# A change to a kernel

A Trainium2 kernel in raw Bass. Each change is traced through the code before it is run; then its result is given, and at the end why.

## The inputs

From the reference program:

~~~python
D_MODEL = 1024
BATCH = 1
SEQ = 1024
DEPTH = 1
DEC_BATCH = 8
DEC_SEQ = 1
PAST_LEN = 4096
PAGE_SIZE = 128
R_HEADS = 8
R_HEAD = 64
D_R = R_HEADS * R_HEAD
W_LORA = 64
A_LORA = 64
D_SHIFT = 3 * D_R + W_LORA + A_LORA
RWKV_SPLITS = (D_R, 2 * D_R, 3 * D_R, 3 * D_R + W_LORA)
RWKV_GN_EPS = 64e-5
N_HEADS = 8
N_KV = 2
HEAD_DIM = 64
D_N = N_HEADS * HEAD_DIM
D_KV = N_KV * HEAD_DIM
CMP_LEN = 32
CMP_STRIDE = 16
CMP_RATIO = CMP_LEN // CMP_STRIDE
SEL_BLOCK = 64
SEL_RATIO = SEL_BLOCK // CMP_STRIDE
N_SELECT = 16
WINDOW = 512
Q_BLOCK = 128
N_BRANCH = 3
P_DIM = 256
NORM_EPS = 1e-6
IN_SIZES = (D_SHIFT, D_R, D_N, D_KV, D_KV, D_KV, D_KV, D_KV, D_KV, N_BRANCH * N_HEADS, D_N, 2 * D_MODEL)
IN_SPLITS = tuple(int(c) for c in np.cumsum(IN_SIZES)[:-1])
D_IN = sum(IN_SIZES)
kernel_name = 'hybrid_rwkv7_nsa_decode_step'
~~~

The reference program's inputs, by name, type and shape:

~~~text
x_prompt: float32 [1, 1024, 1024]
x_sample: float32 [8, 1, 1024]
cache_k_cmp: float32 [1, 320, 128, 2, 64]
cache_v_cmp: float32 [1, 320, 128, 2, 64]
cache_k_sel: float32 [1, 320, 128, 2, 64]
cache_v_sel: float32 [1, 320, 128, 2, 64]
cache_k_win: float32 [1, 8, 512, 2, 64]
cache_v_win: float32 [1, 8, 512, 2, 64]
state_wkv: float32 [1, 8, 8, 64, 64]
state_shift: float32 [1, 8, 1664]
page_table: int32 [8, 32]
p_prompt: float32 [1, 1, 1024, 256]
p_sample: float32 [1, 8, 1, 256]
norm_g: float32 [1, 1024]
w_in: float32 [1, 1024, 6040]
rwkv_mu: float32 [1, 1664]
rwkv_w0: float32 [1, 512]
rwkv_wB: float32 [1, 64, 512]
rwkv_a0: float32 [1, 512]
rwkv_aB: float32 [1, 64, 512]
rwkv_k_k: float32 [1, 512]
rwkv_k_a: float32 [1, 512]
rwkv_r_k: float32 [1, 8, 64]
rwkv_ln_w: float32 [1, 512]
rwkv_ln_b: float32 [1, 512]
cmp_w1: float32 [1, 2, 2, 16, 64, 64]
cmp_b1: float32 [1, 2, 64]
cmp_w2: float32 [1, 2, 64, 64]
proj_r: float32 [1, 512, 1024]
proj_n: float32 [1, 512, 1024]
w_out: float32 [1, 1024, 1024]
w_pe: float32 [1, 256, 1024]
pe_norm_g: float32 [1, 1024]
w_pg: float32 [1, 1024, 1024]
final_norm_g: float32 [1024]
~~~

## The kernel

This version passes the check below. Parts that the changes do not touch are left out, as marked.

~~~python
from contextlib import ExitStack
import concourse.bass as bass
from concourse import mybir
F32 = mybir.dt.float32
I32 = mybir.dt.int32
ALU = mybir.AluOpType
ACT = mybir.ActivationFunctionType
AX = mybir.AxisListType
P = 128
D = 1024
KC = D // P
NP = 1024
NB = 8
NT = NP // P
TT = NP + NB
CG = TT // 3
HD = 64
# ... lines 18 to 23 left out
KVW = 6 * 128 + 24
# ... lines 25 to 32 left out
V_NG, V_MU, V_W0, V_A0, V_KK, V_KA, V_RK, V_LW, V_LB, V_B1 = 0, 8, 21, 25, 29, 33, 37, 41, 45, 49
# ... lines 34 to 36 left out
class Order:
    def __init__(self, eng, sem):
        self.eng, self.sem, self.n = eng, sem, 0
    def __call__(self, ins):
        self.n += 1
        ins.then_inc(self.sem, 1)
        self.eng.wait_ge(self.sem, self.n)
        return ins
class Stage(ExitStack):
    def __init__(self, nc):
        super().__init__()
        self.nc, self.sems = nc, []
    def sem(self, name):
        self.sems.append(self.nc.alloc_semaphore(name))
        return self.sems[-1]
    def __exit__(self, *exc):
        done = super().__exit__(*exc)
        if self.sems and exc[0] is None:
            self.nc.clear_and_free_semaphores(self.sems)
            self.nc.all_engine_barrier()
        return done
class Stores:
    def __init__(self, sem):
        self.sem, self.n = sem, 0
# ... lines 61 to 65 left out
def bc(ap, axis, n):
    a = ap.unsqueeze(axis)
    shape = list(a.shape)
    shape[axis] = n
    return a.broadcast_to(shape)
def sample_step(nc, k, x, o, ctx):
# ... lines 72 to 91 stand in the diff
    def turn(pe):
        for a in range(6):
            last = nc.tensor.transpose(k.ps[0:4 * NB, 4 + a // 4, (a % 4) * P:(a % 4 + 1) * P],
                                       k.svT[:, a, :, :].rearrange("p b q -> p (b q)"), k.ident[:])
        last.then_inc(vt_ps, 1)
    def copy(act):
        act.wait_ge(vt_ps, 1)
        nc.scalar.activation(vt[:, 0:4, :], k.ps[0:4 * NB, 4, :].rearrange("p (a n) -> p a n", n=P), ACT.Copy).then_inc(vt_o, 1)
# ... lines 100 to 106 stand in the diff
        order = Order(dve, od)
        def over_v(a):
            return bc(v[:, a, :], 1, HD)
        def over_k(ap):
# ... lines 111 to 126 stand in the diff
        order(nc.vector.tensor_tensor(sq[:], out[:], out[:], ALU.mult))
        order(nc.vector.tensor_reduce(var[:], sq[:], AX.X, ALU.add))
        nc.vector.tensor_scalar(var[:], var[:], 1.0 / HD, GN_EPS, ALU.mult, ALU.add).then_inc(sqd, 1)
        dve.wait_ge(root, 1)
        order(nc.vector.reciprocal(var[:], var[:]))
        order(nc.vector.scalar_tensor_tensor(out=out[:], in0=out[:], scalar=var[:, 0:1], in1=lw[:], op0=ALU.mult,
# ... lines 133 to 138 stand in the diff
            src = k.ps[h, 6, 0:NR].rearrange("p (b t q) -> p q t b", b=NB, q=2)
            order(nc.vector.tensor_tensor(k.bon_s[h], src[:, q], k.bon_s[h], ALU.add))
        order(nc.vector.tensor_tensor(k.zgr[:, :, NP:TT], k.bon_s[:], k.zgr[:, :, NP:TT], ALU.mult))
    def root_(act):
        act.wait_ge(sqd, 1)
        nc.scalar.activation(var[:], var[:], ACT.Sqrt).then_inc(root, 1)
    def turn_back(pe):
        pe.wait_ge(dupd, 2)
# ... lines 147 to 164 stand in the diff
        def _(sp):
# ... lines 166 to 185 stand in the diff
                    u = 2 * i + h
                    if u >= 4:
                        pe.wait_ge(out_a, u - 3)
                    for c in range(KC):
                        if i == 0 and h == 0:
                            pe.wait_ge(in_w[c], 16)
# ... lines 192 to 218 stand in the diff
    r, c = p[:, None] % HD, np.arange(HD)[None, :]
    t = {"ident": np.eye(P), "ident2": (r == c), "upper1": (r < c) & (r // 2 == c // 2), "lower": c < r}
    t["level_mask"] = np.stack([(r // (2 * b) == c // (2 * b)) & (r // b % 2 == 1) & (c // b % 2 == 0)
                                for b in (1,) + LEVELS], 1)
    t["gmask"] = np.concatenate([r <= c, r < c], 1)
    t["chunk_mask"] = np.broadcast_to(np.arange(HT) % HD != 0, (P, HT))
    slopes = 2.0 ** (-np.arange(1, 9.0))
    dist = p[:, None] - (np.arange(W_SEL)[None] - (NP - P))
    sel = np.where(dist >= 0, dist, BIG)
    dist = p[:, None] - (np.arange(W_WIN)[None] - 512)
    win = np.where((dist >= 0) & (dist <= 512), dist, BIG)
    dist = p[:, None] - 16 * (np.arange(W_CMP)[None] - 8 * (NT - 1)) - 15.5
    cmp = np.where(dist >= 15.5, dist, BIG)
    t["dist"] = np.concatenate([sel, win, cmp], 1)
    head_slope = slopes[np.arange(NPAIR)[None] + 4 * (p[:, None] // HD)]
    t["q_scale"] = -HD ** -0.5 / head_slope
    t["q_unscale"] = head_slope
    t["seen"] = (p >= 31)[:, None]
    q, r = np.arange(NROW), np.arange(8.0)
    pages = np.arange(NPAGE)[:, None, None]
# ... lines 239 to 256 left out
PAGE_TABLES = ("page_of", "mod8")
# ... lines 258 to 260 left out
def project_input(nc, k, x, o):
    ring, w_ring = 4, 4
    order = ([(n, g) for g in range(3) for n in range(Z_FIRST)] + [(n, g) for n in range(Z_FIRST, ZT) for g in range(3)])
    place = {ng: u for u, ng in enumerate(order)}
    done_at = [1 + max(place[n, g] for g in range(3)) for n in range(ZT)]
    with Stage(nc) as ctx:
        def sb(name, shape):
            return ctx.enter_context(nc.sbuf_tensor(name, shape, F32))
        rows = sb("vec_rows", [NV, P])
        xt, sq = sb("x_tok", [P, NT + 1, D]), sb("x_sq", [P, D])
        ss, sd, eps = sb("x_ss", [P, NT + 1]), sb("x_sd", [P, NT + 1]), sb("x_eps", [P, 1])
# ... lines 272 to 280 left out
        squared, rooted, rs_done, normed, turned, out_a, out_v = (ctx.sem(n) for n in (
# ... lines 282 to 284 left out
        summed, copied = ctx.sem("z_summed"), ctx.sem("z_copied")
        saved, last_t, last_o = ctx.sem("z_saved"), ctx.sem("z_last_turned"), ctx.sem("z_last_copied")
        diffed, mixed, lora_in = ctx.sem("z_diffed"), ctx.sem("z_mixed"), ctx.sem("tanh_done")
        block = ctx.enter_context(nc.Block())
# ... lines 289 to 339 left out
        def _(pool):
            nc.gpsimd.memset(rows[:], 0.0).then_inc(zeroed, 1)
            nc.gpsimd.memset(k.ident[:], 0.0).then_inc(zeroed, 1)
            nc.gpsimd.memset(k.bdones[:], 0.0).then_inc(zeroed, 1)
            nc.gpsimd.memset(eps[:], NORM_EPS).then_inc(zeroed, 1)
            nc.gpsimd.memset(k.ones[:], 1.0).then_inc(zeroed, 1)
            pool.wait_ge(zeroed, 5)
            nc.gpsimd.affine_select(out=k.ident[:], in_=k.ident[:], compare_op=ALU.not_equal, fill=1.0, base=0,
                                    pattern=[[-1, P]], channel_multiplier=1).then_inc(eye_made, 1)
            pool.wait_ge(st_o, 1)
            for n, t in enumerate(Z_TILES):
                if n >= ring:
                    pool.wait_ge(mixed, n - ring + 1)
                pool.wait_ge(copied, done_at[n])
                s = d[:, n % ring, :]
                nc.gpsimd.tensor_scalar(s[:, 0:1], k.zT[:, t, 0:1], -1.0, None, ALU.mult).then_inc(diffed, 1)
                nc.gpsimd.tensor_tensor(s[:, 1:NP], k.zT[:, t, 0:NP - 1], k.zT[:, t, 1:NP], ALU.subtract).then_inc(diffed, 1)
                nc.gpsimd.tensor_tensor(s[:, NP:TT], st[:, t, :], k.zT[:, t, NP:TT], ALU.subtract).then_inc(diffed, 1)
        @block.tensor
        def _(pe):
            def turn(i):
                pe.wait_ge(normed, i + 1)
                m = tokens(i)
                for b in range(2):
                    if i > 2:
                        pe.wait_ge(out_v if b else out_a, 1 if i == 3 else i)
# ... lines 366 to 369 left out
                    last.then_inc(turned, 1)
            def product(u):
# ... lines 372 to 375 left out
                pe.wait_ge(out_a, last_tile + 1)
                pe.wait_ge(out_v, last_tile + 1)
                if u >= 6:
                    pe.wait_ge(copied, u - 5)
# ... lines 380 to 385 left out
            nc.tensor.transpose(k.ps[:, 0, 0:NV], rows[:], k.ident[0:NV, 0:NV]).then_inc(vec_t, 1)
# ... lines 387 to 389 left out
            for u in range(len(order)):
# ... lines 391 to 393 left out
                if u == NT:
                    pe.wait_ge(in_st, 16)
                    pe.wait_ge(out_v, NT + 1)
# ... lines 397 to 493 left out
NU = 2 * NPAIR
# ... lines 495 to 507 left out
    for first, width in side_columns(i // 3)[i % 3]:
# ... lines 509 to 518 left out
    before = early + sum(SIDE_FIRST) + (m - 1) * sum(SIDE_SLOTS)
    n = before + sum((SIDE_LAST if m == NU else SIDE_SLOTS)[:slot])
    return SIDE_TOTAL if m == NU and slot == len(SIDE_LAST) else n
def rwkv_prompt(nc, k, x, o):
    with Stage(nc) as ctx:
        w, s = Named(), Named()
        def sb(name, shape):
            return ctx.enter_context(nc.sbuf_tensor(name, shape, F32))
# ... lines 527 to 537 left out
        w.V, w.B, w.K = (sb(f"rw_{n}", [P, 2, 4, HD]) for n in ("V", "B", "K"))
        w.X, w.XT, w.T1 = (sb(f"rw_{n}", [P, 8, HD]) for n in ("X", "XT", "T1"))
# ... lines 540 to 548 left out
        (s.sgw, s.sga, s.ksqd, s.eid, s.end, s.endsd, s.exd, s.sqd, s.rnroot, s.rsroot) = (ctx.sem(f"rw_{n}_done") for n in (
            "sig_w", "sig_a", "k_squared", "ei", "en", "ends", "ex", "o_squared", "k_root", "o_root"))
        (s.a_out, s.v_out, s.b_out, s.k_out, s.y_out, s.xt_out, s.wq_out, s.o_out, s.side_out) = (
            ctx.sem(f"rw_{n}_out") for n in ("a", "v", "b", "k", "y", "xt", "wq", "o", "side"))
# ... lines 553 to 560 left out
        block = ctx.enter_context(nc.Block())
# ... lines 562 to 589 left out
        def _(sp):
            w_rows = x.w_in[0].rearrange("(c p) n -> p c n", p=P)
            for i in range(2, SIDE_TILES):
                sp.wait_ge(s.side, 3 * (i - 1))
                load_side(sp, w.side, k.in_side, w_rows, i)
            sp.wait_ge(s.st_out, NPAIR)
            k.stores(sp.dma_start(o.p_wkv[0, 0].rearrange("h v n -> v h n"), k.wkv[:]))
            k.stores.wait(sp)
# ... lines 598 to 887 left out
        def _(act):
            copied = [0]
# ... lines 890 to 947 left out
            def turned(dst, bank):
# ... lines 949 to 1085 left out
        def _(dve):
# ... lines 1087 to 1131 left out
            def centre(m):
# ... lines 1133 to 1135 left out
                nc.vector.tensor_tensor(w.xc[:], w.oT[:, m % 2, :], k.ps[:, 5, :], ALU.subtract).then_inc(s.cent, 1)
# ... lines 1137 to 1195 left out
            for m in range(NU):
# ... lines 1197 to 1214 left out
                nc.vector.tensor_tensor(w.XT[:], gu[:, :, 1, :], bc(k.tab["upper1"][:], 1, 8), ALU.mult).then_inc(s.xu, 1)
# ... lines 1216 to 1220 left out
                nc.vector.tensor_tensor(w.X[:], w.X[:], idb, ALU.add).then_inc(s.x_out, 1)
# ... lines 1222 to 1292 left out
                                          ).then_inc(s.st_out, 1)
                if m + 2 < NU:
                    k_scale(m + 2)
            centre(NU - 1)
            var_eps(NU - 1)
            o_recip(NU - 1)
# ... lines 1299 to 1360 stand in the diff
        for kv in range(2):
            for u in range(2):
                sp.dma_start(w1[half * HD:(half + 1) * HD, kv, :, u, :],
                             x.cmp_w1[0, kv, u].rearrange("j d e -> d j e")).then_inc(sem, 16)
                n += 1
    sp.dma_start(w2[:], x.cmp_w2[0].rearrange("k e f -> e k f")).then_inc(sem, 16)
# ... lines 1367 to 1415 stand in the diff
class PromptPlan:
    def __init__(self):
        self.N = 4 * NT
        self.steps, self.last_step = [], []
        for n in range(self.N):
            i = AT_ORDER[n % NT]
            full, rest = [], []
            for br, w in ((1, self.width(n, 1)), (2, self.width(n, 2)), (0, NCMP)):
                for lo in range(0, w, 512):
                    part = (n, br, lo, min(512, w - lo), lo + 512 >= w)
                    (full if part[3] == 512 else rest).append(part)
            packed = []
            for part in rest:
# ... lines 1429 to 1467 left out
        for (n, br, g), m in self.freed.items():
            first = min(s for s, parts in enumerate(self.steps) for part in parts if part[0] == n and part[1] == br)
            assert m is None or where["T", self.last_piece[m]] < where["S", first], (n, br, g, m)
    def turns(self, s, queue, waiting, ready):
# ... lines 1472 to 1475 left out
        self.events += [("V", pc) for pc in waiting] + [("T", pc) for pc in now]
# ... lines 1477 to 1499 left out
def attend_prompt(nc, k, x, o):
    plan = PromptPlan()
    NPT = AT_SLOTS
    with Stage(nc) as ctx:
        def sb(name, shape):
            return ctx.enter_context(nc.sbuf_tensor(name, shape, F32))
# ... lines 1506 to 1509 left out
        scored, masked, expd, capped, coef, scaled, pt_ps, pt_a, pt_v, pvd, gatedo = (ctx.sem(n) for n in (
# ... lines 1511 to 1513 left out
        block = ctx.enter_context(nc.Block())
# ... lines 1515 to 1530 left out
        def _(sp):
            sp.dma_start(k.xn_dram, k.xnT[:]).then_inc(xn_out, 16)
            w1 = k.cw1[:].rearrange("p a j u e -> p (a j u e)").rearrange("p (j d u e) -> p j d u e", j=16, d=2, u=2)
            assert load_block_weights(sp, x, w1, 0, in_w1) == BLOCK_DMAS
            store_tokens(sp, k, x, o)
            k.stores.wait(sp)
            sp.wait_ge(xn_out, 16)
            sp.wait_ge(in_w1, 16 * BLOCK_DMAS)
        @block.tensor
        def _(pe):
# ... lines 1541 to 1553 left out
            def turn(pc):
# ... lines 1555 to 1563 left out
                last.then_inc(pt_ps, 1)
# ... lines 1565 to 1585 left out
        def copied(pc):
# ... lines 1587 to 1618 left out
        def _(dve):
            exped = [0]
            def mask(s):
                dve.wait_ge(scored, s + 1)
                at = 0
                for n, br, lo, w, final in plan.steps[s]:
# ... lines 1625 to 1627 left out
                    dist = k.dist_sel if br == 1 else k.dist_near
# ... lines 1629 to 1672 left out
        def _(pool):
            for n in range(plan.N):
                j, i = n // NT, AT_ORDER[n % NT]
                pool.wait_ge(coef, n + 1)
                for br in (1, 2, 0):
                    for g in range(2):
                        at, gate = column(n, br, g), 8 * br + 4 * g + j
                        every = region(n, br, g, 0, plan.width(n, br))
                        nc.gpsimd.tensor_scalar(every, every, ls[:, at:at + 1], k.gates[:, i, gate:gate + 1], ALU.mult,
                                                ALU.mult).then_inc(scaled, 1)
CHUNK_TABLES = ("cmp_bias",)
LATER_TABLES = ("dup8", "slot_no", "block_pos", "slot_of", "own_row", "win_bias", "unit_of")
NPAGE = 32
PAST = 4096
NSLOT = 15
NROW = NSLOT * 8
# ... lines 1689 to 1700 left out
def compress_sample(nc, k, x):
    ring, units = 4, [(kv, q) for kv in range(2) for q in range(NB // 2)]
    with Stage(nc) as ctx:
        def sb(name, shape, dt=F32):
            return ctx.enter_context(nc.sbuf_tensor(name, shape, dt))
        w1 = [k.cw1[:].rearrange("p a j u e -> p (a j u e)").rearrange("p (j d u e) -> p j d u e", j=16, d=2, u=2),
              sb("cmp_w1v", [P, 16, 2, 2, HD])]
        w2 = k.cw2
# ... lines 1709 to 1713 left out
        first, hid = sb("s_first", [HD, 1 + 4 * 256]), sb("s_hid", [HD, 1 + 4 * 256])
        kcT = sb("s_kcT", [P, 2, 256])
        in_tab, in_later, in_w, in_xn = (ctx.sem(n) for n in ("in_tab", "in_later_tabs", "in_cmp_w1v", "in_xnT"))
        in_c = [ctx.sem(f"in_chunks{n}") for n in range(ring)]
        zeroed, qz, tr, conv, fd, hd, sd, w2p, w2o, scd, sco = (ctx.sem(n) for n in (
            "sc_zeroed", "q_spread", "c_turned",
            "c_conv", "c_first", "c_hidden", "c_silu", "c_w2", "c_w2_out", "c_scored", "c_scores_out"))
        block = ctx.enter_context(nc.Block())
        rows = [c[0].rearrange("n (q j) g d -> (n q) (j g d)", j=16) for c in (x.cache_k_cmp, x.cache_v_cmp)]
        NU = len(units)
# ... lines 1724 to 1728 left out
        def _(sp):
            for n in CHUNK_TABLES:
                sp.dma_start(k.tab[n][:], x.tab[n]).then_inc(in_tab, 16)
            sp.wait_ge(tr, 4)
            assert load_block_weights(sp, x, w1[1], 1, in_w) == BLOCK_DMAS
            for n in LATER_TABLES:
                sp.dma_start(k.tab[n][:], x.tab[n]).then_inc(in_later, 16)
            sp.wait_ge(conv, NU - 1)
            sp.dma_start(k.xnT[:], k.xn_dram).then_inc(in_xn, 16)
            sp.wait_ge(tr, 4 * NU)
            mg_rows = x.w_in[0].rearrange("(c p) n -> p c n", p=P)
            for n in range(2):
                sp.dma_start(spare[:, n * D:(n + 1) * D].rearrange("p (c n) -> p c n", n=P),
                             mg_rows[:, :, OFF_MGR + n * P:OFF_MGR + (n + 1) * P]).then_inc(k.in_mg[n], 16)
            sp.wait_ge(in_later, 16 * len(LATER_TABLES))
            sp.wait_ge(in_xn, 16)
        @block.gpsimd
        def _(pool):
            nc.gpsimd.memset(first[:, 0:1], 0.0).then_inc(zeroed, 1)
            nc.gpsimd.memset(hid[:, 1024:1025], 0.0).then_inc(zeroed, 1)
            nc.gpsimd.memset(k.qbd[:], 0.0).then_inc(zeroed, 1)
            n = 0
            for kv, q in units:
                for m in range(4):
                    if n >= ring:
                        pool.wait_ge(tr, n - ring + 1)
                    b, hf = 2 * q + m // 2, m % 2
                    pool.indirect_dma_start(out=raw[n % ring].rearrange("p q b -> p (q b)"), out_offset=None, in_=rows[kv],
                                            in_offset=bass.IndirectOffsetOnAxis(ap=k.chunk_idx[:, hf, b:b + 1], axis=0)
                                            ).then_inc(in_c[n % ring], 16)
                    n += 1
        @block.tensor
        def _(pe):
            def convolve(v, part):
                kv, s, dh = units[v][0], v % 2, part // 2
# ... lines 1764 to 1770 left out
            def project(v):
                kv, s = units[v][0], v % 2
# ... lines 1773 to 1814 left out
        def _(act):
            def second_out(v):
                kv, q = units[v]
# ... lines 1818 to 1826 left out
            for v in range(NU):
                kv = units[v][0]
# ... lines 1829 to 1833 left out
                nc.scalar.activation(by_block(first[:, 1:1025]), conv_out(slice(0, HD), v % 2), ACT.Identity,
                                     bias=k.vec[0:HD, V_B1 + kv:V_B1 + kv + 1]).then_inc(fd, 1)
# ... lines 1836 to 1839 left out
        def _(dve):
# ... lines 1841 to 1844 left out
            def turn(v):
# ... lines 1846 to 1878 left out
class MergeGates:
    def __init__(self, nc, k, x, ctx, banks, place):
        self.nc, self.k, self.banks, self.w, self.in_w = nc, k, banks, place, k.in_mg
        self.summed, self.copied = ctx.sem("mg_summed"), ctx.sem("mg_sigmoid")
        self.rows = x.w_in[0].rearrange("(c p) n -> p c n", p=P)
        self.at, self.out = 0, 0
    def load(self, sp, n):
# ... lines 1886 to 1932 left out
def attend_sample(nc, k, x):
    NBG, NBLK, HB = 2 * NB, 64, 32
    with Stage(nc) as ctx:
        def sb(name, shape):
            return ctx.enter_context(nc.sbuf_tensor(name, shape, F32))
# ... lines 1938 to 1943 left out
        kT = [kT01[:, 0], kT01[:, 1], kT23[:, 0], kT23[:, 1]]
        kwT = [kT01[:, 0, 0:4], kT01[:, 0, 4:8], kT01[:, 1, 0:4], kT01[:, 1, 4:8]]
        prob, probT = sb("sel_prob", [P, 8, P]), sb("sel_probT", [P, 8, P])
        dist, slope = sb("sel_dist", [P, 8, P]), sb("slope_of", [P, NBG, HB])
# ... lines 1948 to 1965 left out
        od, c_lowd, c_turned, c_dgd, c_spread, c_shift, c_exp, c_sums = (ctx.sem(n) for n in (
            "chain_order", "c_low_done", "c_low_turned", "c_diag_done", "c_low_spread", "c_shifted", "c_exped", "c_sums_ps"))
        w_lowd, w_turned, w_dgd, w_spread, w_shift, w_exp, w_sums, w_done = (ctx.sem(n) for n in (
            "w_low_done", "w_low_turned", "w_diag_done", "w_low_spread", "w_shifted", "w_exped", "w_sums_ps", "w_normed"))
        pgd, pt_, dupd, dupr, rowt, rowo, rowc, sp_, idx_ok, distd = (ctx.sem(n) for n in (
            "pg_done", "pg_turned", "pages_dup", "rows_of_pages", "slots_done", "slots_turned", "slots_copied", "slots_spread", "sel_idx_ok",
            "sel_dist_done"))
# ... lines 1973 to 1977 left out
        summed, turned = ctx.sem("s_units_summed"), ctx.sem("s_units_turned")
        mg = MergeGates(nc, k, x, ctx, (6, 7), place[:, 2 * D:4 * D].rearrange("p (r c n) -> p r c n", r=2, n=P))
        block = ctx.enter_context(nc.Block())
# ... lines 1981 to 1985 left out
        def _(sp):
            sp.dma_start(kw, x.cache_k_win[0].rearrange("b (p r) g d -> p b (r g d)", r=4)).then_inc(in_kw, 16)
            sp.dma_start(tie, x.tab["tie_mask"]).then_inc(in_t, 16)
            sp.wait_ge(zeroed, 4)
            sp.dma_start(dist[0:NBG], x.tab["sel_dist"].rearrange("n (r q) -> n r q", q=P)).then_inc(in_d, 16)
            sp.dma_start(slope[0:NBG], x.tab["slope_of"].rearrange("n (u l) -> n u l", l=HB)).then_inc(in_d, 16)
            for dst, at in ((ring_k, 2 * P), (ring_v[0], 3 * P)):
                sp.dma_start(dst[NROW:P, :, 0:P], bc(k.row_s[:, at:at + P], 1, 4)).then_inc(in_own, 16)
            sp.dma_start(vw, x.cache_v_win[0].rearrange("b (p r) g d -> p b (r g d)", r=4)).then_inc(in_vw, 16)
            for n in range(2, 4):
                mg.load(sp, n)
            sp.wait_ge(wpv, 1)
            sp.wait_ge(in_own, 32)
            sp.dma_start(ring_v[1][NROW:P], ring_v[0][NROW:P]).then_inc(in_own1, 16)
            for n in range(4, KC):
                mg.load(sp, n)
            sp.wait_ge(ktr, 32)
            for u in range(2):
                load_merge_pair(sp, k, x, u)
# ... lines 2005 to 2246 left out
            nc.vector.tensor_scalar(k.sel_idx[:], k.ps[0:NROW, 2, P:P + NBG], k.tab["mod8"][0:NROW, 0:1], None,
                                    ALU.add).then_inc(idx_ok, 1)
# ... lines 2249 to 2317 left out
        summed, copied, added, gated, sigd, joined, s_made, tx_made, tz_made = (ctx.sem(n) for n in (
            "m_summed", "m_copied", "m_added", "m_gated", "m_sigmoid", "m_joined", "m_operands", "m_input_sums", "m_branch_sums"))
        block = ctx.enter_context(nc.Block())
# ... lines 2321 to 2360 left out
        def _(sp):
            for u in range(2, MERGE_UNITS):
                sp.wait_ge(summed, 14 * (last_round(u - 2) + 1))
                load_merge_pair(sp, k, x, u)
                if u == GATE_UNITS + 1:
                    sp.wait_ge(summed, 14 * GATE_UNITS)
                    sp.dma_start(k.w_out[:], x.w_out[0].rearrange("(c p) n -> p c n", p=P)).then_inc(in_wo, 16)
            sp.wait_ge(in_wo, 16)
# ... lines 2369 to 2504 left out
        def _(pool):
            for r in range(GATE_UNITS + 1, MERGE_ROUNDS, 2):
                u, n = unit_of(r)
                for b, (j, h) in enumerate(((0, 0), (1, 1), (0, 1), (1, 0))):
                    for i in range(2):
                        f = u % 4 + 4 * j
                        pool.wait_ge(gated, 8 * (r - GATE_UNITS) + 2 * b + i + 1)
                        to = k.mT[:, f, columns(i, h)]
                        nc.gpsimd.tensor_tensor(to, to, gate_block(f, i, h), ALU.add).then_inc(joined, 1)
def finish_tokens(nc, k, x, o):
    Q, LO, NPR = D // 4, NP - 24, NT // 2
    BA, BB, BCC = (0, 1), 2, 3
    with Stage(nc) as ctx:
        def sb(name, shape):
            return ctx.enter_context(nc.sbuf_tensor(name, shape, F32))
# ... lines 2520 to 2547 left out
        block = ctx.enter_context(nc.Block())
# ... lines 2549 to 2602 left out
        def _(pe):
            def product(name, u):
                left, right, bank, first = factors(name, u)
# ... lines 2606 to 2665 left out
            def turn(p):
# ... lines 2667 to 2768 left out
        def _(act):
            def turned(v):
# ... lines 2771 to 2796 left out
            def square_y(p, j, half, ready, count):
                v, first = 2 * p + j, half == 1
# ... lines 2799 to 2874 left out
        def _(dve):
            def operand_sums(u):
# ... lines 2877 to 2888 left out
                nc.vector.tensor_tensor(to[3], part(0, 1, p), to[1], ALU.subtract).then_inc(s_made, 1)
# ... lines 2890 to 2910 left out
            def gated(p, half, n):
# ... lines 2912 to 2933 left out
            def weight_sums(w, n, done):
                if n:
                    dve.wait_ge(done, n)
                to, one, other = ((wot[:, 0], w[:, 0:4, cols(1)], w[:, 0:4, cols(0)]), (wot[:, 1], w[:, 4:8, cols(1)], wot[:, 0]),
                                  (w[:, 0:4, cols(1)], w[:, 4:8, cols(1)], w[:, 0:4, cols(1)]),
                                  (wot[:, 2], w[:, 4:8, cols(0)], wot[:, 1]))[n]
                nc.vector.tensor_tensor(to, one, other, ALU.subtract).then_inc(done, 1)
            dve.wait_ge(zeroed, 4)
            for t in range(4):
                rows = slice(32 * t, 32 * (t + 1))
                nc.vector.tensor_copy(quad[rows, :].rearrange("p (a n) -> p a n", n=32), bc(k.ident[rows, rows], 1, 4)).then_inc(made, 1)
# ... lines 2945 to 2951 left out
            for p in range(NPR):
# ... lines 2953 to 2966 left out
                if p == 0:
                    for c in range(2):
                        for hf in range(2):
                            dve.wait_ge(p_t, 2 * c + hf + 1)
                            nc.vector.tensor_copy(pT[:, c, hf * 512:(hf + 1) * 512], k.ps[:, 4 + 2 * c + hf, :]).then_inc(p_o, 1)
                    dve.wait_ge(sht_ps, 1)
                    nc.vector.tensor_copy(pT[:, :, NP:TT], k.ps[:, 1, 256:256 + 2 * NB].rearrange("p (a b) -> p a b", b=NB)).then_inc(p_o, 1)
# ... lines 2974 to 3013 left out
def hybrid_trunk(nc, tables, ins, outs):
    x, o = Named(), Named()
    x.tab = tables
# ... lines 3017 to 3022 left out
     o.p_shift, o.sk_cmp, o.sv_cmp, o.sk_sel, o.sv_sel, o.sk_win, o.sv_win, o.s_wkv, o.s_shift) = outs
    with ExitStack() as ctx:
        k = Named()
        k.tab = {}
        def sb(name, shape, dt=F32):
            return ctx.enter_context(nc.sbuf_tensor(name, shape, dt))
        k.stores = Stores(ctx.enter_context(nc.semaphore("stored")))
# ... lines 3030 to 3034 left out
        k.ps = ctx.enter_context(nc.psum_tensor("ps", [P, 8, 512], F32))
        k.ident = sb("ident", [P, P])
# ... lines 3037 to 3040 left out
        k.vec = sb("vec", [P, NV])
        k.omka = sb("omka", [P, NPAIR])
        early = ctx.enter_context(ExitStack())
        def sb(name, shape):
            return early.enter_context(nc.sbuf_tensor(name, shape, F32))
# ... lines 3046 to 3052 left out
        k.tab["seen"], k.tab["q_unscale"] = sb("seen", [P, 1]), sb("q_unscale", [P, NPAIR])
        k.zgr, k.zgn, k.qT = zT[:, 0:4, :], zT[:, 4:8, :], zT[:, 8:12, :]
        with ExitStack() as rw:
            for n in RW_TABLES:
                k.tab[n] = rw.enter_context(nc.sbuf_tensor(n, list(x.tab[n].shape), F32))
            k.lora = rw.enter_context(nc.sbuf_tensor("rw_lora", [P, DR], F32))
            k.side_w = rw.enter_context(nc.sbuf_tensor("rw_side_w", [P, 2, KC, P], F32))
            k.last_rows = rw.enter_context(nc.sbuf_tensor("last_rows", [NB + 1, ZT * P], F32))
            project_input(nc, k, x, o)
            rwkv_prompt(nc, k, x, o)
        k.gate_s = sb("gate_s", [NB, 24])
        k.row_s = sb("row_s", [NB, 6 * P])
        k.rowT_s = sb("rowT_s", [P, 4, NB])
        k.q_s = sb("q_s", [P, NPAIR, NB])
        k.pages_i, k.chunk_idx = (early.enter_context(nc.sbuf_tensor(n, shape, I32)) for n, shape in (
            ("pages_i", [NB, NPAGE]), ("chunk_idx", [P, 2, NB])))
        k.pages, k.tab["mod8"] = sb("pages_f", [NB, NPAGE]), sb("mod8", [P, 2])
        cmp_w = ExitStack()
        k.cw1 = cmp_w.enter_context(nc.sbuf_tensor("cmp_w1", [P, 2, 16, 2, HD], F32, side="right"))
        k.cw2 = cmp_w.enter_context(nc.sbuf_tensor("cmp_w2", [HD, 2, HD], F32, side="right"))
        with ExitStack() as pr:
            def psb(name, shape):
                return pr.enter_context(nc.sbuf_tensor(name, shape, F32))
# ... lines 3076 to 3088 stand in the diff
                return sa.enter_context(nc.sbuf_tensor(name, shape, dt))
            for n in CHUNK_TABLES + LATER_TABLES:
                k.tab[n] = ssb(n, list(x.tab[n].shape))
            k.qbd = ssb("qbd", [P, NB, 8])
            k.s_cmp, k.s_win, k.n_win = ssb("s_cmp", [P, 2, NQ]), ssb("s_win", [P, 4, NQ]), ssb("n_win", [NB, NQ])
            q_place = zT[:, 8:12, :].rearrange("p a t -> p (a t)")
# ... lines 3095 to 3098 left out
            k.mT = ctx.enter_context(nc.sbuf_tensor("mT", [P, KC, TT], F32, side="right"))
            k.ring_k = ctx.enter_context(nc.sbuf_tensor("ring_k", [P, 4, 8 * P], F32, side="right"))
# ... lines 3101 to 3103 left out
        k.w_out = ctx.enter_context(nc.sbuf_tensor("w_out", [P, KC, D], F32, side="right"))
# ... lines 3105 to 3140 left out
~~~

## The check

Each version is built for the chip and then run in the instruction-level simulator with its race detector on. The run must end, and the outputs must be finite and agree with the reference within bounds. A version can fail by a data race, a semaphore race, a deadlock, NaN or inf, wrong values, a read of memory that it has not written, or a refusal by the build. The simulator fills memory that was never written with NaN and refuses most reads of bytes that still belong to an earlier tile.

## Change 1, to the kernel above

~~~diff
--- before.py
+++ after.py
@@ -72,20 +72,21 @@
     NR = NB * 8
     def sb(name, shape):
         return ctx.enter_context(nc.sbuf_tensor(name, shape, F32))
-    S, T = sb("s_state", [NR, HD, HD]), sb("s_term", [NR, HD, HD])
-    vt = sb("s_vec_t", [4 * NB, 6, P])
+    state = sb("s_state", [2 * NR, HD, HD])
+    S, T = state[0:NR], state[NR:2 * NR]
+    vt = k.kvtok[0:4 * NB, NT, 0:6 * P].rearrange("p (a n) -> p a n", n=P)
     v = sb("s_vec", [NR, 6, HD])
     lw, lb = sb("s_lw", [NR, HD]), sb("s_lb", [NR, HD])
     sa, out, dup = sb("s_sa", [NR, HD]), sb("s_out", [NR, HD]), sb("s_dup", [NR, 2, HD])
     mean, var, sq = sb("s_mean", [NR, 1]), sb("s_var", [NR, 1]), sb("s_sq", [NR, HD])
-    in_s, vt_ps, vt_o, v_out, v_in, od, sqd, root, dps, dupd, dvd = (ctx.sem(n) for n in (
-        "in_state", "sv_turned", "sv_copied", "sv_stored", "sv_loaded", "rs_order", "rs_sq", "rs_root", "rs_turned",
+    in_s, vt_ps, vt_o, v_out, v_in, od, oj, sqd, root, dps, dupd, dvd = (ctx.sem(n) for n in (
+        "in_state", "sv_turned", "sv_copied", "sv_stored", "sv_loaded", "rs_order", "rs_join_order", "rs_sq", "rs_root", "rs_turned",
         "rs_dup", "rs_dve"))
     scratch = nc.dram_tensor("sample_vectors", [6, 4 * NB, P], F32, kind="Internal").ap()
     R, W, K, V, KK, BA = range(6)
     one = Named()
     def load(sp):
-        sp.dma_start(S[:], x.state_wkv[0].rearrange("b h i j -> (b h) i j")).then_inc(in_s, 16)
+        sp.dma_start(S, x.state_wkv[0].rearrange("b h i j -> (b h) i j")).then_inc(in_s, 16)
         for b in range(NB):
             for dst, src in ((lw, x.rwkv_ln_w), (lb, x.rwkv_ln_b)):
                 sp.dma_start(dst[b * 8:(b + 1) * 8, :], src[0].rearrange("(h n) -> h n", n=HD)).then_inc(in_s, 16)
@@ -100,7 +101,7 @@
         nc.scalar.activation(vt[:, 4:6, :], k.ps[0:4 * NB, 5, 0:256].rearrange("p (a n) -> p a n", n=P), ACT.Copy).then_inc(vt_o, 1)
     def spread(sp):
         sp.wait_ge(vt_o, 2)
-        sp.dma_start(scratch.rearrange("a q n -> q a n"), vt[:]).then_inc(v_out, 16)
+        sp.dma_start(scratch.rearrange("a q n -> q a n"), vt).then_inc(v_out, 16)
         sp.wait_ge(v_out, 16)
         sp.dma_start(v[:], scratch.rearrange("a q (h n) -> (q h) a n", n=HD)).then_inc(v_in, 16)
     def compute(dve):
@@ -111,16 +112,16 @@
             return bc(ap, 2, HD)
         dve.wait_ge(v_in, 16)
         dve.wait_ge(in_s, 17 * 16)
-        order(nc.vector.tensor_tensor(T[:], S[:], over_v(KK), ALU.mult))
-        order(nc.vector.tensor_reduce(sa[:], T[:], AX.X, ALU.add))
-        order(nc.vector.tensor_tensor(S[:], S[:], over_v(W), ALU.mult))
-        order(nc.vector.tensor_tensor(T[:], over_k(sa[:]), over_v(BA), ALU.mult))
-        order(nc.vector.tensor_tensor(S[:], S[:], T[:], ALU.subtract))
-        order(nc.vector.tensor_tensor(T[:], over_k(v[:, V, :]), over_v(K), ALU.mult))
-        nc.vector.tensor_tensor(S[:], S[:], T[:], ALU.add).then_inc(dvd, 1)
+        order(nc.vector.tensor_tensor(T, S, over_v(KK), ALU.mult))
+        order(nc.vector.tensor_reduce(sa[:], T, AX.X, ALU.add))
+        order(nc.vector.tensor_tensor(S, S, over_v(W), ALU.mult))
+        order(nc.vector.tensor_tensor(T, over_k(sa[:]), over_v(BA), ALU.mult))
+        order(nc.vector.tensor_tensor(S, S, T, ALU.subtract))
+        order(nc.vector.tensor_tensor(T, over_k(v[:, V, :]), over_v(K), ALU.mult))
+        nc.vector.tensor_tensor(S, S, T, ALU.add).then_inc(dvd, 1)
         dve.wait_ge(dvd, 1)
-        order(nc.vector.tensor_tensor(T[:], S[:], over_v(R), ALU.mult))
-        order(nc.vector.tensor_reduce(out[:], T[:], AX.X, ALU.add))
+        order(nc.vector.tensor_tensor(T, S, over_v(R), ALU.mult))
+        order(nc.vector.tensor_reduce(out[:], T, AX.X, ALU.add))
         order(nc.vector.tensor_reduce(mean[:], out[:], AX.X, ALU.add))
         order(nc.vector.tensor_scalar(mean[:], mean[:], 1.0 / HD, None, ALU.mult))
         order(nc.vector.tensor_scalar(out[:], out[:], mean[:, 0:1], None, ALU.subtract))
@@ -133,6 +134,8 @@
                                              op1=ALU.mult))
         for n in range(2):
             nc.vector.tensor_tensor(dup[:, n, :], out[:], lb[:], ALU.add).then_inc(dupd, 1)
+    def join(dve):
+        order = Order(dve, oj)
         dve.wait_ge(dps, 1)
         for q in range(2):
             h = slice(q * HD, (q + 1) * HD)
@@ -147,18 +150,28 @@
         nc.tensor.transpose(k.ps[:, 6, 0:NR], dup[:].rearrange("p a n -> p (a n)"), k.ident[0:NR, 0:NR]).then_inc(dps, 1)
     def store(sp):
         sp.wait_ge(dvd, 1)
-        k.stores(sp.dma_start(o.s_wkv[0].rearrange("b h i j -> (b h) i j"), S[:]))
-    one.load, one.turn, one.copy, one.spread, one.compute = load, turn, copy, spread, compute
+        k.stores(sp.dma_start(o.s_wkv[0].rearrange("b h i j -> (b h) i j"), S))
+    one.load, one.turn, one.copy, one.spread, one.compute, one.join = load, turn, copy, spread, compute, join
+    one.copied, one.stored = vt_o, v_out
     one.root, one.turn_back, one.store = root_, turn_back, store
     return one
 def project_tokens(nc, k, x, o):
-    half, quarter = KVW // 2, KVW // 4
+    half, quarter, nch = KVW // 2, KVW // 4, NP // 16
+    slots = (0, 1, 2, 4)
     with Stage(nc) as ctx:
         w = ctx.enter_context(nc.sbuf_tensor("w_kv", [P, KC, KVW], F32))
+        pages_t = ctx.enter_context(nc.sbuf_tensor("pages_t", [NPAGE, NB], F32))
+        first = ctx.enter_context(nc.sbuf_tensor("p_first", [HD, 2, 2, NCMP], F32))
+        hid = ctx.enter_context(nc.sbuf_tensor("p_hid", [HD, 2, 2, NCMP], F32))
         in_w = [ctx.sem(f"in_wkv{c}") for c in range(KC)]
         summed = ctx.sem("kv_summed")
-        out_a = ctx.sem("kv_by_act")
+        out_a, turned, rows_a = ctx.sem("kv_by_act"), ctx.sem("rows_turned"), ctx.sem("rows_by_act")
         in_cw, in_dist, in_page = ctx.sem("in_cmp_w"), ctx.sem("in_dist"), ctx.sem("in_page_tabs")
+        paged, pt_ps, ix_ps, rt_ps, gated, rest = (ctx.sem(n) for n in (
+            "pages_float", "pages_turned", "pages_spread", "row_s_turned", "gates", "small_rows"))
+        conv, fd, hd_, sd, outp, od = (ctx.sem(n) for n in (
+            "cmp_conv", "cmp_first", "cmp_hidden", "cmp_silu", "cmp_out_ps", "cmp_out"))
+        w1, w2 = k.cw1, k.cw2
         one = sample_step(nc, k, x, o, ctx)
         block = ctx.enter_context(nc.Block())
         @block.sync
@@ -166,20 +179,28 @@
             for c in range(KC):
                 sp.dma_start(w[:, c, :], x.w_in[0, c * P:(c + 1) * P, OFF_KV:OFF_KV + KVW]).then_inc(in_w[c], 16)
             one.load(sp)
-            sp.dma_start(k.dist_sel, x.tab["dist"][:, 0:W_SEL]).then_inc(in_dist, 16)
-            sp.dma_start(k.dist_near[:], x.tab["dist"][:, W_SEL:]).then_inc(in_dist, 16)
             sp.dma_start(k.pages_i[:], x.page_table).then_inc(in_page, 16)
             for n in PAGE_TABLES:
                 sp.dma_start(k.tab[n][:], x.tab[n]).then_inc(in_page, 16)
+            sp.dma_start(k.dist_sel, x.tab["dist"][:, 0:W_SEL]).then_inc(in_dist, 16)
+            sp.dma_start(k.dist_near[:], x.tab["dist"][:, W_SEL:]).then_inc(in_dist, 16)
             one.spread(sp)
-            assert load_cmp_weights(sp, x, k.cw1, k.cw2, in_cw) == CMP_DMAS
+            assert load_cmp_weights(sp, x, w1, w2, in_cw) == CMP_DMAS
             one.store(sp)
             k.stores.wait(sp)
-            sp.wait_ge(in_cw, 16 * CMP_DMAS)
             sp.wait_ge(in_dist, 32)
-            sp.wait_ge(in_page, 16 * (1 + len(PAGE_TABLES)))
         @block.tensor
         def _(pe):
+            def turn_rows(i):
+                pe.wait_ge(out_a, 2 * i + 2)
+                if i >= 2:
+                    pe.wait_ge(rows_a, i - 1)
+                else:
+                    pe.wait_ge(one.copied, 2)
+                for n in range(4):
+                    last = nc.tensor.transpose(k.ps[:, 4 + i % 2, n * P:(n + 1) * P],
+                                               k.kvtok[:, i, slots[n] * P:(slots[n] + 1) * P], k.ident[:])
+                last.then_inc(turned, 1)
             one.turn(pe)
             for i in range(NT):
                 for h in range(2):
@@ -192,27 +213,104 @@
                         last = nc.tensor.matmul(k.ps[:, u % 4, 0:half], k.xnT[:, c, i * P:(i + 1) * P],
                                                 w[:, c, h * half:(h + 1) * half], start=(c == 0), stop=(c == KC - 1))
                     last.then_inc(summed, 1)
+                if i:
+                    turn_rows(i - 1)
+                if i == 4:
+                    pe.wait_ge(paged, 1)
+                    nc.tensor.transpose(k.ps[0:NPAGE, 6, 0:NB], k.pages[:], k.ident[0:NB, 0:NB]).then_inc(pt_ps, 1)
+                if i == 7:
+                    pe.wait_ge(paged, 2)
+                    pe.wait_ge(in_page, 16 * (1 + len(PAGE_TABLES)))
+                    for hf in range(2):
+                        last = nc.tensor.matmul(k.ps[:, 6, 16 + hf * NB:16 + (hf + 1) * NB], k.tab["page_of"][:, hf, :], pages_t[:],
+                                                start=True, stop=True)
+                    last.then_inc(ix_ps, 1)
             for c in range(KC):
                 for t in range(4):
                     last = nc.tensor.matmul(k.ps[32 * t:32 * t + NB, 7, 0:quarter], k.xnT[:, c, NP:TT],
                                             w[:, c, t * quarter:(t + 1) * quarter], start=(c == 0), stop=(c == KC - 1))
             last.then_inc(summed, 1)
+            turn_rows(NT - 1)
+            pe.wait_ge(rest, 2)
             one.turn_back(pe)
+            pe.wait_ge(rows_a, NT)
+            pe.wait_ge(in_cw, 16 * CMP_DMAS)
+            for kv in range(2):
+                for j in range(16):
+                    for g in range(2):
+                        h = slice(g * HD, (g + 1) * HD)
+                        last = nc.tensor.matmul(k.ps[:, g, kv * nch:(kv + 1) * nch],
+                                                w1[h, kv, j, :, :].rearrange("p u e -> p (u e)"),
+                                                k.kT[h, kv, j:NP:16], start=(j == 0), stop=(j == 15))
+            last.then_inc(conv, 1)
+            pe.wait_ge(out_a, 2 * NT + 4)
+            for n in range(4):
+                last = nc.tensor.transpose(k.ps[:, 4, n * NB:(n + 1) * NB],
+                                           k.kvtok[0:NB, NT, slots[n] * P:(slots[n] + 1) * P], k.ident[0:NB, 0:NB])
+            last.then_inc(rt_ps, 1)
+            pe.wait_ge(sd, 1)
+            for g in range(2):
+                h = slice(g * HD, (g + 1) * HD)
+                nc.tensor.matmul(k.ps[h, 2, 0:NCMP], w2[:, 0, :], hid[:, 0, g, :], start=True, stop=True)
+                last = nc.tensor.matmul(k.ps[0:NCMP, 3, g * HD:(g + 1) * HD], hid[:, 1, g, :], w2[:, 1, :],
+                                        start=True, stop=True)
+            last.then_inc(outp, 1)
         @block.scalar
         def _(act):
+            def rows_out(i):
+                act.wait_ge(turned, i + 1)
+                nc.scalar.activation(k.kT[:, :, i * P:(i + 1) * P], k.ps[:, 4 + i % 2, :].rearrange("p (a n) -> p a n", n=P),
+                                     ACT.Copy).then_inc(rows_a, 1)
             one.copy(act)
             for u in range(2 * NT):
                 i, h = u // 2, u % 2
                 act.wait_ge(summed, u + 1)
                 nc.scalar.activation(k.kvtok[:, i, h * half:(h + 1) * half], k.ps[:, u % 4, 0:half], ACT.Copy).then_inc(out_a, 1)
+                if h and i:
+                    rows_out(i - 1)
+                if u == 11:
+                    one.root(act)
+            rows_out(NT - 1)
             act.wait_ge(summed, 2 * NT + 1)
+            act.wait_ge(one.stored, 16)
             for t in range(4):
                 nc.scalar.activation(k.kvtok[0:NB, NT, t * quarter:(t + 1) * quarter], k.ps[32 * t:32 * t + NB, 7, 0:quarter],
                                      ACT.Copy).then_inc(out_a, 1)
-            one.root(act)
+            act.wait_ge(out_a, 2 * NT + 4)
+            nc.scalar.activation(k.gates[:], k.kvtok[:, 0:NT, 6 * P:KVW], ACT.Sigmoid).then_inc(gated, 1)
+            nc.scalar.activation(k.gate_s[:], k.kvtok[0:NB, NT, 6 * P:KVW], ACT.Sigmoid).then_inc(gated, 1)
+            act.wait_ge(conv, 1)
+            for kv in range(2):
+                nc.scalar.activation(first[:, kv, :, :], k.ps[0:HD, 0:2, kv * nch:kv * nch + NCMP], ACT.Identity,
+                                     bias=k.vec[0:HD, V_B1 + kv:V_B1 + kv + 1]).then_inc(fd, 1)
+            act.wait_ge(hd_, 2)
+            nc.scalar.activation(hid[:], hid[:], ACT.Silu).then_inc(sd, 1)
+            nc.scalar.activation(k.row_s[:], k.kvtok[0:NB, NT, 0:6 * P], ACT.Copy).then_inc(gated, 1)
+            act.wait_ge(outp, 1)
+            nc.scalar.activation(k.kcT[:], k.ps[:, 2, 0:NCMP], ACT.Copy).then_inc(od, 1)
+            nc.scalar.activation(k.vc[:], k.ps[0:NCMP, 3, 0:P], ACT.Copy).then_inc(od, 1)
         @block.vector
         def _(dve):
+            nc.vector.tensor_tensor(k.q_s[:], k.qT[:, :, NP:TT], bc(k.tab["q_unscale"][:], 2, NB), ALU.mult).then_inc(rest, 1)
+            dve.wait_ge(in_page, 16 * (1 + len(PAGE_TABLES)))
+            nc.vector.tensor_copy(k.pages[:], k.pages_i[:]).then_inc(paged, 1)
             one.compute(dve)
+            dve.wait_ge(pt_ps, 1)
+            nc.vector.tensor_copy(pages_t[:], k.ps[0:NPAGE, 6, 0:NB]).then_inc(paged, 1)
+            dve.wait_ge(ix_ps, 1)
+            for hf in range(2):
+                last = nc.vector.tensor_scalar(k.chunk_idx[:, hf, :], k.ps[:, 6, 16 + hf * NB:16 + (hf + 1) * NB], 8.0,
+                                               k.tab["mod8"][:, 0:1], ALU.mult, ALU.add)
+            last.then_inc(rest, 1)
+            one.join(dve)
+            dve.wait_ge(gated, 1)
+            nc.vector.tensor_scalar(k.gates[:, 0, 0:8], k.gates[:, 0, 0:8], k.tab["seen"][:, 0:1], None, ALU.mult).then_inc(rest, 1)
+            dve.wait_ge(fd, 2)
+            for kv in range(2):
+                nc.vector.tensor_tensor(hid[:, kv, :, :], k.ps[HD:P, 0:2, kv * nch + 1:(kv + 1) * nch],
+                                        first[:, kv, :, :], ALU.add).then_inc(hd_, 1)
+            dve.wait_ge(rt_ps, 1)
+            nc.vector.tensor_copy(k.rowT_s[:], k.ps[:, 4, 0:4 * NB].rearrange("p (a b) -> p a b", b=NB)).then_inc(rest, 1)
 def shape_tables():
     import numpy as np
     p = np.arange(P)
@@ -1299,62 +1397,6 @@
             o_normed(NU - 1)
             o_scaled(NU - 1)
             o_gated(NU - 1)
-def turn_rows(nc, k):
-    slots = (0, 1, 2, 4)
-    with Stage(nc) as ctx:
-        turned, out_a, out_v, gated = ctx.sem("rows_turned"), ctx.sem("rows_by_act"), ctx.sem("rows_by_dve"), ctx.sem("gates")
-        paged, pt_ps, ix_ps = ctx.sem("pages_float"), ctx.sem("pages_turned"), ctx.sem("pages_spread")
-        pages_t = ctx.enter_context(nc.sbuf_tensor("pages_t", [NPAGE, NB], F32))
-        block = ctx.enter_context(nc.Block())
-        @block.tensor
-        def _(pe):
-            for u in range(8):
-                n, h = u // 2, u % 2
-                if u >= 4:
-                    pe.wait_ge(out_v if u % 2 else out_a, (u - 4) // 2 + 1)
-                for i in range(4):
-                    last = nc.tensor.transpose(k.ps[:, u % 4, i * P:(i + 1) * P],
-                                               k.kvtok[:, 4 * h + i, slots[n] * P:(slots[n] + 1) * P], k.ident[:])
-                last.then_inc(turned, 1)
-                if u == 1:
-                    pe.wait_ge(paged, 1)
-                    nc.tensor.transpose(k.ps[0:NPAGE, 5, 0:NB], k.pages[:], k.ident[0:NB, 0:NB]).then_inc(pt_ps, 1)
-                if u == 4:
-                    pe.wait_ge(paged, 2)
-                    for hf in range(2):
-                        last = nc.tensor.matmul(k.ps[:, 6, hf * NB:(hf + 1) * NB], k.tab["page_of"][:, hf, :], pages_t[:],
-                                                start=True, stop=True)
-                    last.then_inc(ix_ps, 1)
-            for n in range(4):
-                last = nc.tensor.transpose(k.ps[:, 4, n * NB:(n + 1) * NB],
-                                           k.kvtok[0:NB, NT, slots[n] * P:(slots[n] + 1) * P], k.ident[0:NB, 0:NB])
-            last.then_inc(turned, 1)
-        @block.scalar
-        def _(act):
-            for u in range(0, 8, 2):
-                act.wait_ge(turned, u + 1)
-                nc.scalar.activation(k.kT[:, u // 2, 0:512], k.ps[:, u % 4, :], ACT.Copy).then_inc(out_a, 1)
-            nc.scalar.activation(k.gates[:], k.kvtok[:, 0:NT, 6 * P:KVW], ACT.Sigmoid).then_inc(gated, 1)
-            nc.scalar.activation(k.gate_s[:], k.kvtok[0:NB, NT, 6 * P:KVW], ACT.Sigmoid).then_inc(gated, 1)
-            nc.scalar.activation(k.row_s[:], k.kvtok[0:NB, NT, 0:6 * P], ACT.Copy).then_inc(gated, 1)
-        @block.vector
-        def _(dve):
-            nc.vector.tensor_copy(k.pages[:], k.pages_i[:]).then_inc(paged, 1)
-            for u in range(1, 8, 2):
-                dve.wait_ge(turned, u + 1)
-                nc.vector.tensor_copy(k.kT[:, u // 2, 512:1024], k.ps[:, u % 4, :]).then_inc(out_v, 1)
-                if u == 1:
-                    dve.wait_ge(pt_ps, 1)
-                    nc.vector.tensor_copy(pages_t[:], k.ps[0:NPAGE, 5, 0:NB]).then_inc(paged, 1)
-            dve.wait_ge(ix_ps, 1)
-            for hf in range(2):
-                nc.vector.tensor_scalar(k.chunk_idx[:, hf, :], k.ps[:, 6, hf * NB:(hf + 1) * NB], 8.0, k.tab["mod8"][:, 0:1],
-                                        ALU.mult, ALU.add).then_inc(out_v, 1)
-            dve.wait_ge(turned, 9)
-            nc.vector.tensor_copy(k.rowT_s[:], k.ps[:, 4, 0:4 * NB].rearrange("p (a b) -> p a b", b=NB)).then_inc(out_v, 1)
-            nc.vector.tensor_tensor(k.q_s[:], k.qT[:, :, NP:TT], bc(k.tab["q_unscale"][:], 2, NB), ALU.mult).then_inc(out_v, 1)
-            dve.wait_ge(gated, 1)
-            nc.vector.tensor_scalar(k.gates[:, 0, 0:8], k.gates[:, 0, 0:8], k.tab["seen"][:, 0:1], None, ALU.mult).then_inc(out_v, 1)
 def load_cmp_weights(sp, x, w1, w2, sem):
     n = 0
     for half in range(2):
@@ -1367,49 +1409,6 @@
     return n + 1
 CMP_DMAS = 9
 NCMP = NP // 16 - 1
-def compress_prompt(nc, k, x):
-    nch = NP // 16
-    with Stage(nc) as ctx:
-        w1, w2 = k.cw1, k.cw2
-        first = ctx.enter_context(nc.sbuf_tensor("p_first", [HD, 2, 2, NCMP], F32))
-        hid = ctx.enter_context(nc.sbuf_tensor("p_hid", [HD, 2, 2, NCMP], F32))
-        conv, fd, hd_, sd, outp, od = (ctx.sem(n) for n in (
-            "cmp_conv", "cmp_first", "cmp_hidden", "cmp_silu", "cmp_out_ps", "cmp_out"))
-        block = ctx.enter_context(nc.Block())
-        @block.tensor
-        def _(pe):
-            for kv in range(2):
-                for j in range(16):
-                    for g in range(2):
-                        h = slice(g * HD, (g + 1) * HD)
-                        last = nc.tensor.matmul(k.ps[:, g, kv * nch:(kv + 1) * nch],
-                                                w1[h, kv, j, :, :].rearrange("p u e -> p (u e)"),
-                                                k.kT[h, kv, j:NP:16], start=(j == 0), stop=(j == 15))
-            last.then_inc(conv, 1)
-            pe.wait_ge(sd, 1)
-            for g in range(2):
-                h = slice(g * HD, (g + 1) * HD)
-                nc.tensor.matmul(k.ps[h, 2, 0:NCMP], w2[:, 0, :], hid[:, 0, g, :], start=True, stop=True)
-                last = nc.tensor.matmul(k.ps[0:NCMP, 3, g * HD:(g + 1) * HD], hid[:, 1, g, :], w2[:, 1, :],
-                                        start=True, stop=True)
-            last.then_inc(outp, 1)
-        @block.scalar
-        def _(act):
-            act.wait_ge(conv, 1)
-            for kv in range(2):
-                nc.scalar.activation(first[:, kv, :, :], k.ps[0:HD, 0:2, kv * nch:kv * nch + NCMP], ACT.Identity,
-                                     bias=k.vec[0:HD, V_B1 + kv:V_B1 + kv + 1]).then_inc(fd, 1)
-            act.wait_ge(hd_, 2)
-            nc.scalar.activation(hid[:], hid[:], ACT.Silu).then_inc(sd, 1)
-            act.wait_ge(outp, 1)
-            nc.scalar.activation(k.kcT[:], k.ps[:, 2, 0:NCMP], ACT.Copy).then_inc(od, 1)
-            nc.scalar.activation(k.vc[:], k.ps[0:NCMP, 3, 0:P], ACT.Copy).then_inc(od, 1)
-        @block.vector
-        def _(dve):
-            dve.wait_ge(fd, 2)
-            for kv in range(2):
-                nc.vector.tensor_tensor(hid[:, kv, :, :], k.ps[HD:P, 0:2, kv * nch + 1:(kv + 1) * nch],
-                                        first[:, kv, :, :], ALU.add).then_inc(hd_, 1)
 W_SEL, W_WIN, W_CMP = NP, 640, 120
 AT_RING, AT_LEAD, AT_GROUP, AT_SLOTS = 6912, 4, 4, 5
 AT_ORDER = (0, 4, 7, 1, 6, 2, 5, 3)
@@ -3076,13 +3075,11 @@
             k.kvtok = psb("kvtok", [P, NT + 1, KVW])
             k.tab["page_of"] = psb("page_of", list(x.tab["page_of"].shape))
             k.dist_sel, k.dist_near = zT[:, 12, 0:W_SEL], psb("dist_near", [P, W_WIN + W_CMP])
-            project_tokens(nc, k, x, o)
             k.kT = psb("kT", [P, 4, NP])
             k.kcT = psb("kcT", [P, NCMP])
             k.vc = psb("vc", [NCMP, P])
             k.gates = psb("gates", [P, NT, 24])
-            turn_rows(nc, k)
-            compress_prompt(nc, k, x)
+            project_tokens(nc, k, x, o)
             attend_prompt(nc, k, x, o)
         with ExitStack() as sa:
             def ssb(name, shape, dt=F32):
~~~

### Trace

1. The hunks, in the diff's order.
 - `sample_step` allocation: `S`, `T` become partition halves of one `state` [128, 64, 64]; `vt` becomes a view of `k.kvtok[0:32, NT, 0:768]`; new semaphore `oj`.
 - `load`, `spread`: `S` and `vt` without `[:]`.
 - `compute`: the same DVE chain on the new `S`, `T`.
 - `join`: the tail of `compute` split off, under `oj`.
 - `store` and exports: adds `one.copied`, `one.stored`, `one.join`.
 - `project_tokens`: absorbs `turn_rows` and `compress_prompt`. It touches PSUM banks 0 to 7 and semaphores `turned`, `rows_a`, `paged`, `pt_ps`, `ix_ps`, `rt_ps`, `gated`, `rest`, `conv`, `fd`, `hd_`, `sd`, `outp`, `od`.
 - The two old functions are removed.
 - `hybrid_trunk`: `kT`, `kcT`, `vc`, `gates` are allocated before `project_tokens`.

2. Allocation of the state. NB is 8, so NR = 64 and `state` is `[2 * NR, HD, HD]` = [128, 64, 64], 16 KiB per partition where two tensors took 32 KiB. `S = state[0:NR]` starts at partition 0, `T = state[NR:2 * NR]` at partition 64. The three later temporaries `sa`, `v`, `out` are [64, ...] tensors and start at partition 0. Before, all operands started at 0. The DMA load fills `state[0:64]`; `T` is first written by the chain, so the read of `T` has a writer.

3. Does the chain stay legal for VectorE? Six of its instructions in turn, with start partitions:
 - `tensor_tensor(T, S, over_v(KK), ALU.mult)`: inputs 0 and 0, output 64.
 - `tensor_reduce(sa[:], T, AX.X, ALU.add)`: one input, 64, output 0.
 - `tensor_tensor(S, S, over_v(W), ALU.mult)`: 0 and 0.
 - `tensor_tensor(T, over_k(sa[:]), over_v(BA), ALU.mult)`: 0 and 0, output 64.
 - `tensor_tensor(S, S, T, ALU.subtract)`: inputs 0 and 64, both in SBUF.
 - `tensor_tensor(S, S, T, ALU.add)`: again 0 and 64.
 The Trainium skill's VectorE page says that the compiler back end compares the start partitions of the SBUF inputs of a `tensor_tensor` and refuses the instruction with NCC_IBIR297 when they differ. Partition 0 is quadrant 0, partition 64 quadrant 2. The subtract and the add each break this rule on a static address. No PSUM operand takes part that would exempt them.

4. Is `vt` in `kvtok` overwritten early? ACT writes `vt` in `one.copy`, counting `vt_o` to 2; `spread` waits 2 and stores with `v_out` 16. ACT's four writes of row NT come after `act.wait_ge(one.stored, 16)`, which is `v_out`. The other token copies write rows 0 to 7. The overlap closes on that wait.

5. PSUM banks 4 and 5. `one.turn` writes them, ACT copies them out; `turn_rows(0)` and `turn_rows(1)` wait `one.copied` 2. For i = 2, `rows_a` 1 means `rows_out(0)` has left bank 4; for i = 7, `rows_a` 6 means `rows_out(5)` has left bank 5. The late `rt_ps` transposes write bank 4 after `rows_a` 8, so bank 4's last reader `rows_out(6)` is past. Ordered.

6. Bank 6. The page transpose at i = 4 waits `paged` 1, DVE copies it and gives `paged` 2, and the i = 7 matmuls wait for that. DVE reads columns 16 to 31 after `ix_ps`; `rest` reaches 2 with the `q_s` write and the second `chunk_idx` write. `turn_back` waits `rest` 2, and its own `dupd` 2. The first `chunk_idx` write has no increment; the skill's engine pages give VectorE a strict FIFO queue, with the next op starting after the pipe drains unless it is not held, and both ops here start at quadrant 0, so the first read precedes the second's completion. No bank conflict appears there.

7. Banks 0 to 3. `conv` writes banks 0 and 1 after `rows_a` 8; `rows_out(7)` stands after all sixteen `out_a` copies on ACT's FIFO, so the token copies are out. `outp` writes banks 2 and 3 after `sd`, later still. ACT's `first` reads partitions 0 to 63 and DVE waits `fd` 2 before reading 64 to 127. DVE's add takes a PSUM input at 64 and `first` from SBUF at 0: one SBUF input, so step 3's rule does not reach it.

8. Can the waits form a cycle? `one.root` sits after u = 11, which needs `summed` 12, from PE's i = 5. PE at i = 4 needs `paged` 1, given by DVE before `compute`. `compute` needs `v_in` and `in_s`, from SP, whose only wait before them is `vt_o` 2. DVE then passes `root`, gives `paged` 2, and PE passes i = 7. `rest` 2 needs `ix_ps`, issued before it. `join` needs `dps` from `turn_back`. `conv`, `hd_`, `sd`, `outp` follow in order. No cycle.

9. Removed waits and moved reads. SP no longer waits `in_cw`, but PE waits 16 * 9 = 144 before `conv`, and `w2` is read after it. SP no longer waits `in_page`; DVE waits 48 before `pages_i` and PE waits 48 before `page_of`. The `seen` multiply on `gates` waits `gated` 1, set by the write of `gates`. `rowT_s` waits `rt_ps`, whose PE source waits `out_a` 20. These close. The SBUF total cannot be formed, as parts of the allocation are left out.

10. Weighing. The semaphore and bank plumbing traces clean. The partition split does not: two `tensor_tensor` instructions have SBUF inputs at partitions 0 and 64. That is static and independent of any schedule, so it is met at the build, ahead of any run. The forecast is a refusal by the build.

Verdict before the run: the build refuses it (chance of passing: 5 in 100).

### Result

The version passed the check. It also gave the right result on a Trainium2 chip.

## Why change 1 passed

A near version deadlocked:

~~~text
DeadlockException: Deadlock detected!
simulate(): machine quiescent with 64 timeline(s) still parked — deadlock:
  core 0 I-8119: parked on SemWait { wait: SyncWait { sync_type: semaphore, id: 125, ant_name: Some("pages_float"), wait_mode: sem_ge_imm, wait_value: Some(1), wait_reg: None }, receive_overhead_ns: 29 }
  core 0 I-8347: parked on SemWait { wait: SyncWait { sync_type: semaphore, id: 118, ant_name: Some("kv_summed"), wait_mode: sem_ge_imm, wait_value: Some(11), wait_reg: None }, receive_overhead_ns: 8 }
[cut]
~~~

From that version to this one:

~~~diff
--- before.py
+++ after.py
@@ -219,5 +219,5 @@
                     pe.wait_ge(paged, 1)
                     nc.tensor.transpose(k.ps[0:NPAGE, 6, 0:NB], k.pages[:], k.ident[0:NB, 0:NB]).then_inc(pt_ps, 1)
-                if i == 6:
+                if i == 7:
                     pe.wait_ge(paged, 2)
                     pe.wait_ge(in_page, 16 * (1 + len(PAGE_TABLES)))
@@ -269,5 +269,5 @@
                 if h and i:
                     rows_out(i - 1)
-                if u == 13:
+                if u == 11:
                     one.root(act)
             rows_out(NT - 1)
@@ -293,7 +293,7 @@
         def _(dve):
             nc.vector.tensor_tensor(k.q_s[:], k.qT[:, :, NP:TT], bc(k.tab["q_unscale"][:], 2, NB), ALU.mult).then_inc(rest, 1)
-            one.compute(dve)
             dve.wait_ge(in_page, 16 * (1 + len(PAGE_TABLES)))
             nc.vector.tensor_copy(k.pages[:], k.pages_i[:]).then_inc(paged, 1)
+            one.compute(dve)
             dve.wait_ge(pt_ps, 1)
             nc.vector.tensor_copy(pages_t[:], k.ps[0:NPAGE, 6, 0:NB]).then_inc(paged, 1)
~~~

The likeliest break was a cycle among PE, DVE and ACT, because `one.compute(dve)` now runs inside a stage where PE waits on DVE part way. At `i == 4` PE executes `pe.wait_ge(paged, 1)`. By then it has raised `summed` 10 times. `compute` stops at `dve.wait_ge(root, 1)`. ACT issues `one.root(act)` only after `u == 11`, which needs `summed` 12, so PE must get past `i == 4` first.

What keeps it right is DVE's `nc.vector.tensor_copy(k.pages[:], k.pages_i[:]).then_inc(paged, 1)` standing before `one.compute(dve)`. Its `in_page` wait is fed by loads that SP issues before `one.spread(sp)`, so `paged` 1 does not depend on `root`. Later `paged` 2 is asked for at `i == 7`, when `summed` is 16.

The near version put `compute` first. Its message shows one engine parked on `pages_float` at 1, which is PE, and one on `kv_summed` at 11, which is ACT at `u = 10`. DVE was likely parked on `root`; the message is cut and does not name it. The rule comes from the code's waits and the message.

The trace in hindsight. Step 3 decided the forecast wrongly. It took `tensor_tensor(S, S, T, ALU.subtract)`, inputs at partitions 0 and 64, as a refusal by the build. The Trainium skill's VectorE page does say the compiler back end refuses this with NCC_IBIR297; the build and the chip run disagree with that sentence.

The same page's hang clause, which no step tested, is the chip risk. It needs a later instruction with no wait on the first. The subtract goes through `order`, which waits, and the add is followed by `dve.wait_ge(dvd, 1)`, so neither is exposed.

Step 6 misused the held rule: equal start quadrants mean the second op is not held, so it may start before the first finishes. Other pages give VectorE a strict FIFO queue. Step 7's bank claim is better closed by `turn_rows(7)` waiting `out_a` 16. Step 8 named the deciding line correctly, but `vt_o` 2 is not SP's only wait before `v_in`: `spread` also has `sp.wait_ge(v_out, 16)`, which SP's own store feeds, so no cycle comes of it.

To carry over. When a chain that waits on another engine is merged into a stage, place before the chain's wait every increment that engine needs in order to reach its signal, counting the semaphore at each stop. For two SBUF tensor inputs of a VectorE instruction in different quadrants, check that a wait on it or an explicit drain follows each such instruction.
